# A change to a kernel

A Trainium2 kernel in Tile. Each change is traced through the code before it is run; then its result is given, and at the end why.

## The inputs

From the reference program:

~~~python
D_MODEL = 1024
BATCH = 1
SEQ = 256
DEPTH = 2
CHUNK = 64
SB_BLOCK = 128
EPS = 1e-6
GLA_HEADS = 4
GLA_HEAD_K = 64
GLA_HEAD_V = 128
GLA_DK = GLA_HEADS * GLA_HEAD_K
GLA_DV = GLA_HEADS * GLA_HEAD_V
GLA_GATE_RANK = 16
GLA_GATE_NORMALIZER = 16.0
SB_HEADS = 8
SB_HEAD_DIM = 64
SB_D = SB_HEADS * SB_HEAD_DIM
MIX_WIDTH = GLA_DV + SB_D
IN_WIDTH = 2 * GLA_DK + 2 * GLA_DV + GLA_GATE_RANK + 3 * SB_D
CONV_WIDTH = 31
D_FF = -(-8 * D_MODEL // (3 * 256)) * 256
N_EVEN = (DEPTH + 1) // 2
N_ODD = DEPTH // 2
DEPTH_2 = 1
GRID_W = 64
CTX_LEN = 256
MLA_HEADS = 4
MLA_Q_LORA = 256
MLA_KV_LORA = 128
MLA_NOPE = 128
MLA_ROPE = 64
MLA_V = 128
MLA_WIDTH = MLA_HEADS * MLA_V
ROPE_BASE = 10000.0
ATTN_BLOCK = 128
HG_HEADS = 4
HG_K = 128
HG_V = 64
HG_WIDTH = HG_HEADS * HG_V
HG_CHUNK = 64
FN_GROUPS = 4
FN_GROUP_DIM = 64
FN_WIDTH = FN_GROUPS * FN_GROUP_DIM
MIX_WIDTH_2 = MLA_WIDTH + HG_WIDTH + FN_WIDTH
FFN_HIDDEN = -(-8 * D_MODEL // (3 * 256)) * 256
O_CQ = 0
def setup_inputs(seed=0):
    out = dict(first_inputs(seed))
    for name, value in second_inputs(seed + 1).items():
        if name != "x":
            out[name + "_2"] = value
    return out
def setup_inputs(seed=0):
    import zlib
    import numpy as np
    out = dict(_drawn_inputs(seed))
    spreads = {}
    factors = {'hy_sb_q_norm': 4.834,
     'hy_sb_k_norm': 5.265,
     'cv_b_pw1': 5.537,
     'cv_b_dw': 2.832,
     'cv_ln_b': 5.964,
     'cv_b_pw2': 3.645,
     'ctx_2': 3.852,
     'b_mod_2': 2.721,
     'norm1_g_2': 8.0,
     'norm2_g_2': 16.706,
     'q_norm_g_2': 8.0,
     'kv_norm_g_2': 8.0,
     'hg_norm_g_2': 8.0}
    for name, (base, spread) in spreads.items():
        noise = np.random.default_rng([zlib.crc32(name.encode()), seed]).standard_normal(out[name].shape)
        drawn = base * np.exp(spread * noise) if base else spread * noise
        out[name] = __import__('jax').numpy.asarray(drawn.astype(out[name].dtype))
    for name, factor in factors.items():
        out[name] = (out[name] * factor).astype(out[name].dtype)
    return out
~~~

## The kernel

This version passes the check below. Parts that the changes do not touch are left out, as marked.

~~~python
import math
from contextlib import ExitStack
import numpy as np
import concourse.bass as bass
import concourse.tile as tile
from concourse import mybir
from concourse._compat import with_exitstack
F32 = mybir.dt.float32
F32R = mybir.dt.float32r
U8 = mybir.dt.uint8
AF = mybir.ActivationFunctionType
ALU = mybir.AluOpType
AX = mybir.AxisListType
PSUM = bass.MemoryType.PSUM
P = 128
T = 256
D = 1024
KT = 8
DFF = 2816
FT = DFF // P
EPS = 1e-6
LV = 7
WPRIO = 100
VEC = {}
# ... lines 25 to 32 left out
NVEC = _n
def table(entries):
    tab, n = {}, 0
    for name, w in entries:
        tab[name] = (n, w)
        n += w
    return tab, n
C1, NC1 = table((("ones", 128), ("ident", 128), ("bd64", 128)))
CL, NCL = table((("suf16", 128), ("ind16", 2), ("tri", 128), ("past", 128), ("nones", 128)))
CX, NCX = table((("sufs", 128), ("pres", 128)))
CM, NCM = table((("cm", 1792),))
CF, NCF = table((("cs64", 256), ("ct", 512), ("st", 512)))
CR, NCR = table((("cos", 256), ("sin", 256), ("perm", 128)))
CPE = (3, 4, 5, 6, 7)
NCV = 9 * 31 + 1 + 32 * len(CPE)
XW = T + 2
WARM = 11
RATE = 3
F0A, F0B = 1, 2
BESIDE = "hhkqh0h1h2hhhf3"
KO = (0, 1, 2, 6, 7, 4, 5, 3)
# ... lines 54 to 61 left out
    def put(name, a):
        for key, tab in (("c1", C1), ("cl", CL), ("cx", CX), ("cm", CM), ("cf", CF), ("cr", CR)):
            if name in tab:
                o, w = tab[name]
                c[key][:, o:o + w] = np.asarray(a).reshape(128, w)
# ... lines 67 to 77 left out
        half, slot = divmod(lv + 1, 4)
# ... lines 79 to 128 left out
def pack_b(w, order=None):
    k, n = w.shape
    kt = k // 128
    a = w.reshape(kt, 128, n // 128, 128).transpose(2, 1, 0, 3)
    if order is not None:
        a = a[np.asarray(order)]
    a = a.reshape(-1, 2, 128, kt * 128).transpose(0, 2, 1, 3)
    return np.ascontiguousarray(a.reshape(a.shape[0], 128, 2 * kt * 128))
def pack_a(w, nblk):
    k, n = w.shape
    kt = k // 128
    a = w.reshape(nblk, kt // nblk, 128, n).transpose(0, 2, 1, 3)
    return np.ascontiguousarray(a.reshape(nblk, 128, (kt // nblk) * n))
def pack_down(w):
    a = w.reshape(2, 11, 128, 8, 128).transpose(3, 0, 2, 1, 4)
    return np.ascontiguousarray(a.reshape(16, 128, 11 * 128))
def fm(a):
    return np.ascontiguousarray(a.T.reshape(8, 128, 256).transpose(1, 0, 2).reshape(128, 2048))
def layout(inp):
# ... lines 148 to 151 left out
    def pv(name, a):
        s, w = VEC[name]
        vec[:, s:s + w] = a.reshape(w, 128).T
# ... lines 155 to 210 left out
    o["w_hi"] = pack_a(w[:, 1984:2240], 1)
    o["w_hg"] = pack_b(w[:, 2240:2496])
    o["w_fn"] = pack_b(w[:, 2496:2752])
    wq = g["w_uq_2"][0].reshape(256, 4, 192)
# ... lines 215 to 221 left out
    o["w_o2"] = pack_b(g["w_out_2"][0])
    o["w_gu2"] = pack_b(g["w_gate_up_2"][0], [a for j in range(FT) for a in (j, FT + j)])
    o["w_dn2"] = pack_down(g["w_down_2"][0])
    return o
class Net:
    def __init__(self, ctx, tc, ap, out, stop=None):
        self.ctx, self.tc, self.nc, self.ap, self.out, self.stop = ctx, tc, tc.nc, ap, out, stop
        self.last_mm = {}
        self.act_cls, self.act_pre, self.act_ops = None, None, []
        self.n = 0
        self.paced, self.rate = [], 0
        self.lane, self.turn = None, {"a": 1, "s": 1}
    def name(self, s):
        self.n += 1
        return f"{s}_{self.n}"
    def t(self, pool, shape, tag, dt=F32, bufs=None):
        kw = {} if bufs is None else {"bufs": bufs}
        return pool.tile(list(shape), dt, tag=tag, name=self.name(tag), **kw)
    def ps(self, shape, tag="a"):
        lane = self.lane
        if lane is None:
            self.turn[tag] = lane = 1 - self.turn[tag]
        return self.t(self.pp, shape, f"{tag}{lane}")
    def mm(self, pt, out, lhsT, rhs, start, stop):
        self.last_prod = i = self.nc.tensor.matmul(out, lhsT, rhs, start=start, stop=stop)
        self.order(pt, i)
    def order(self, pt, i):
        key = id(pt)
        prev = self.last_mm.get(key)
        if prev is not None:
            self.after(i, prev[1])
        self.last_mm[key] = (pt, i)
    def tr(self, pt, out, in_):
        k = in_.shape[0]
        i = self.nc.tensor.transpose(out, in_, self.c1("ident")[:k, :k])
        self.order(pt, i)
    def mm3(self, pt, out, a, b, n, ks=None):
        for i, k in enumerate(ks or range(n)):
            ah, al = a(k)
            bh, bl = b(k)
            self.mm(pt, out, ah, bh, i == 0, False)
            self.mm(pt, out, ah, bl, False, False)
            self.mm(pt, out, al, bh, False, i == n - 1)
    def c1(self, name):
        o, w = C1[name]
        return self.c1t[:, o:o + w]
    def cl(self, name):
        o, w = CL[name]
        return self.clt[:, o:o + w]
    def cf(self, name):
        o, w = CF[name]
        return self.cft[:, o:o + w]
    def cr(self, name):
        o, w = CR[name]
        return self.crt[:, o:o + w]
    def v(self, name, j=0, n=1):
        o, w = VEC[name]
        return self.vec[:, o + j:o + j + n]
    def wblk(self, src, cuts=None, prio=WPRIO, after=None):
        f = src.shape[-1]
        with self.tc.high_priority(offset=prio):
            raw = self.t(self.wp, [P, 2048], "wraw", bufs=3)
            self.last_load = i = self.nc.sync.dma_start(out=raw[:, :f], in_=src)
            if after is not None:
                self.after(i, after)
            return self.cutsplit(raw, cuts or [f // 2, f // 2])
    def cutsplit(self, raw, cuts):
        nc = self.nc
        parts, o = [], 0
        for c in cuts:
            h = self.t(self.wp, [P, 1024], "wh", F32R, bufs=3)
            l = self.t(self.wp, [P, 1024], "wl", F32R, bufs=3)
            x = raw[:, o:o + c]
            self.last_hi = nc.scalar.activation(h[:, :c], x, AF.Copy)
            self.last_lo = i = nc.vector.tensor_tensor(l[:, :c], x, h[:, :c].bitcast(F32), op=ALU.subtract)
            parts.append((h, l))
            o += c
            self.pace(i)
        return parts
    def pace(self, i):
        for _ in range(self.rate):
            if not self.paced:
                return
            self.after(self.paced.pop(0)(), i)
    def act(self, out, in_, func, **kw):
        cls = {AF.Exp: "natural_log_exp_and_others", AF.Ln: "natural_log_exp_and_others",
               AF.Silu: "silu_and_others", AF.Sigmoid: "sigmoid_and_others"}[func]
        if self.act_cls != cls:
            p = self.nc.scalar.preload_act_table_set(cls)
            for q in self.act_ops:
                self.after(p, q)
            self.act_cls, self.act_pre, self.act_ops = cls, p, []
        i = self.nc.scalar.activation(out, in_, func, **kw)
        self.after(i, self.act_pre)
        self.act_ops.append(i)
        return i
    def after(self, i, prev):
        self.tc.add_manual_dep(
            i.ins, prev.ins.name,
            mybir.DependencyInfo(mybir.DependencyClass.NoSync, mybir.DependencyReason.DATA),
            reason="order")
    def xtiles(self):
        x = self.xset()
        return [(x[:, k, 0, 0:T], x[:, k, 1, 0:T]) for k in range(KT)]
    def xshift(self, j):
        nc = self.nc
        x = self.xset()
        sh = self.mod[:, j:j + KT].unsqueeze(2).to_broadcast([P, KT, 2])
        nc.scalar.activation(x[:, :, 0, T:XW], sh, AF.Copy)
        nc.vector.tensor_tensor(
            x[:, :, 1, T:XW], sh, x[:, :, 0, T:XW].bitcast(F32), op=ALU.subtract)
        return [[(x[:, k, 0, 0:n], x[:, k, 1, 0:n]) for k in range(KT)] for n in (T, XW)]
    def xset(self):
        x = self.t(self.xp, [P, 2 * KT * XW], "x", F32R)
        return x.rearrange("p (k i t) -> p k i t", k=KT, i=2)
    def col_b(self, w, kt, x, pt, out, ks=None):
        wh, wl = w
        self.mm3(pt, out, lambda k: (wh[:, k * P:(k + 1) * P], wl[:, k * P:(k + 1) * P]),
                 lambda k: x[k], kt, ks)
    def rows_a(self, parts, n, x, tt, pt, out):
        per = KT // len(parts)
        ts = slice(tt * P, (tt + 1) * P)
        self.mm3(pt, out, lambda k: (x[k][0][:, ts], x[k][1][:, ts]),
                 lambda k: tuple(w[:, (k % per) * n:(k % per + 1) * n] for w in parts[k // per]),
                 KT)
    def rstd(self, pt, n, scale, out=None):
        nc = self.nc
        v = self.t(self.tp, [P, 512], "rsv", bufs=1)
        y = self.t(self.tp, [P, 512], "rsy", bufs=1)
        u = self.t(self.tp, [P, 512], "rsu", bufs=1)
        v, y, u = v[:, :n], y[:, :n], u[:, :n]
        nc.vector.tensor_scalar(v, pt, scale, EPS, op0=ALU.mult, op1=ALU.add)
        self.act(u, v, AF.Ln)
        self.act(y, u, AF.Exp, scale=-0.5)
        nc.scalar.activation(u, y, AF.Square)
        nc.vector.tensor_tensor(u, u, v, op=ALU.mult)
        nc.vector.tensor_scalar(u, u, -0.5, 1.5, op0=ALU.mult, op1=ALU.add)
        out = y if out is None else out
        nc.vector.tensor_tensor(out, y, u, op=ALU.mult)
        return out
    def acc_sq(self, k, st, src=None, after=None, fold=True):
        nc = self.nc
        s = self.t(self.tp, [P, T], "sq", bufs=2)
        i = nc.scalar.activation(s, (src or self.h)[k], AF.Square)
        if after is not None:
            self.after(i, after)
        if k and (k < KT - 1 or fold):
            a = self.t(self.tp, [P, T], "sqa", bufs=2)
            nc.gpsimd.tensor_tensor(a, st["acc"][0], s, op=ALU.add)
            s = a
        st["acc"] = [s] if fold or k < KT - 1 else [st["acc"][0], s]
    def norm_rstd(self, st, copy=True):
        self.norm_power(st)
        return self.norm_spread(st, copy)
    def norm_power(self, st, behind=None, after=None):
        nc = self.nc
        sums = st.get("sums")
        if sums is None:
            sums = self.ps([P, 2], "s")
            acc = st["acc"]
            for tt in range(2):
                for a in acc:
                    self.mm(sums, sums[:, tt:tt + 1], a[:, tt * P:(tt + 1) * P], self.ones1,
                            a is acc[0], a is acc[-1])
                    if behind is not None:
                        self.after(self.last_prod, behind)
                        behind = None
        v = self.t(self.tp, [P, 4], "pw", bufs=2)
        i = nc.vector.tensor_scalar(v[:, 0:2], sums, 1.0 / D, EPS, op0=ALU.mult, op1=ALU.add)
        if after is not None:
            self.after(i, after)
        self.last_pow = nc.gpsimd.tensor_tensor(
            v[:, 2:4], v[:, 0:2], self.half.to_broadcast([P, 2]), op=ALU.pow)
        st["tok"] = v[:, 2:4]
    def norm_spread(self, st, copy=True, behind=None):
        nc = self.nc
        pt = self.ps([P, T], "s")
        for tt in range(2):
            self.mm(pt, pt[:, tt * P:(tt + 1) * P],
                    st["tok"][:, tt:tt + 1].to_broadcast([P, P]), self.c1("ident"), True, True)
            if tt == 0 and behind is not None:
                self.after(self.last_prod, behind)
        if not copy:
            return pt
        R = self.t(self.rp, [P, T], "rstd")
        nc.scalar.activation(R, pt, AF.Copy)
        return R
    def split_gain(self, k, gain, x):
        nc = self.nc
        nc.scalar.activation(x[k][0], self.h[k], AF.Copy, scale=gain)
        nc.vector.scalar_tensor_tensor(
            x[k][1], self.h[k], gain, x[k][0].bitcast(F32), op0=ALU.mult, op1=ALU.subtract)
    def setup(self):
        nc, tc, ctx = self.nc, self.tc, self.ctx
        e = ctx.enter_context
        self.cp = e(tc.tile_pool(name="const", bufs=1, reuse_waits="tile"))
        self.wp = e(tc.tile_pool(name="w", bufs=1, reuse_waits="tile"))
        self.xp = e(tc.tile_pool(name="x", bufs=2, reuse_waits="tile"))
        self.tp = e(tc.tile_pool(name="tmp", bufs=2, reuse_waits="tile"))
        self.rp = e(tc.tile_pool(name="rp", bufs=2, reuse_waits="tile"))
        self.pp = e(tc.tile_pool(name="ps", bufs=2, space=PSUM))
# ... lines 423 to 430 left out
        self.tri = self.t(self.cp, [P, 3 * P], "trir", F32R)
        ones = self.t(self.cp, [P, P], "ones")
        nc.vector.memset(ones, 1.0)
        pt = self.ps([P, P], "s")
# ... lines 435 to 438 left out
        self.ones, self.ones1 = ones, ones[:, 0:1]
# ... lines 440 to 450 left out
    def mixer0(self):
        nc, tc = self.nc, self.tc
        with ExitStack() as ctx:
            mp = ctx.enter_context(tc.tile_pool(name="m0", bufs=1, reuse_waits="tile"))
            t2 = ctx.enter_context(tc.tile_pool(name="m0t", bufs=2, reuse_waits="tile"))
# ... lines 456 to 460 left out
            def half(j, i):
                self.split_sb(self.first[:, (2 * j + i) * 512:(2 * j + i + 1) * 512],
                              [w[:, i * 512:(i + 1) * 512] for w in parts[j]])
# ... lines 464 to 473 left out
            with tc.tile_pool(name="sq0", bufs=1, reuse_waits="tile") as sp:
# ... lines 475 to 491 left out
            R = self.norm_spread(st)
# ... lines 493 to 630 left out
            S = {}
# ... lines 632 to 648 left out
            for dt in range(2):
# ... lines 650 to 662 left out
                nc.vector.scalar_tensor_tensor(
                    o, o, self.v("gla"), y, op0=ALU.mult, op1=ALU.mult)
                go.append(o)
            gr = []
            for b in range(2):
                sb_pair(2 + b)
                w = self.wblk(self.ap["w_gr"][b])
                for j in range(2):
                    pt = self.ps([P, T])
                    self.col_b(w[j], KT, x, pt, pt)
                    g = self.t(t2, [P, T], f"gr{j}")
                    nc.vector.tensor_tensor(g, pt, R, op=ALU.mult)
                    gr.append(g)
            for i, g in enumerate(gr):
                self.act(g, g, AF.Silu)
                nc.vector.tensor_tensor(
# ... lines 679 to 682 left out
            X = self.xtiles()
            for b in range(4):
                w = self.wblk(self.ap["w_o"][b])
                for j in range(2):
                    pt = self.ps([P, T])
                    self.col_b(w[j], KT, oX, pt, pt, (4, 5, 6, 7, 0, 1, 2, 3))
                    k = b * 2 + j
                    nc.vector.tensor_tensor(self.h[k], pt, self.h[k], op=ALU.add)
# ... lines 691 to 693 left out
    def split_ps(self, pt, x):
        nc = self.nc
        nc.scalar.activation(x[0], pt, AF.Copy)
        nc.vector.tensor_tensor(x[1], pt, x[0].bitcast(F32), op=ALU.subtract)
    def split_sb(self, a, x):
        nc = self.nc
        nc.scalar.activation(x[0], a, AF.Copy)
        nc.vector.tensor_tensor(x[1], a, x[0].bitcast(F32), op=ALU.subtract)
    def ffn(self, x, st, wgu, wdn, finish, fill=None, shift=False):
        nc, tc = self.nc, self.tc
        with ExitStack() as ctx:
            hp = ctx.enter_context(tc.tile_pool(name="hid", bufs=1, reuse_waits="tile"))
            hid = []
            for f in range(FT):
                w = self.wblk(self.ap[wgu][f])
                n = XW if shift else T
                pg = self.ps([P, n])
                self.col_b(w[0], KT, x, pg, pg)
                if f == 0:
                    self.norm_power(st, self.last_prod)
                pu = self.ps([P, n])
                self.col_b(w[1], KT, x, pu, pu)
                if f == 0:
                    R = self.norm_spread(st, behind=self.last_prod)
                g = self.t(self.tp, [P, T], "ffg", bufs=3)
                nc.vector.tensor_tensor(g, pg[:, 0:T], R, op=ALU.mult)
                if shift:
                    b = self.t(self.tp, [P, 2], "ffb", bufs=3)
                    nc.vector.tensor_copy(b[:, 0:1], pg[:, T:T + 1])
                    self.act(g, g, AF.Silu, bias=b[:, 0:1])
                    u = self.t(self.tp, [P, T], "ffy")
                    nc.vector.tensor_tensor(u, pu[:, 0:T], R, op=ALU.mult)
                    nc.vector.tensor_copy(b[:, 1:2], pu[:, T:T + 1])
                    nc.vector.scalar_tensor_tensor(
                        g, u, b[:, 1:2], g, op0=ALU.add, op1=ALU.mult)
                else:
                    self.act(g, g, AF.Silu)
                    nc.vector.tensor_tensor(g, g, pu, op=ALU.mult)
                hx = (self.t(hp, [P, T], f"hh{f}", F32R), self.t(hp, [P, T], f"hl{f}", F32R))
                self.split_sb(g, hx)
                hid.append(hx)
                if fill is not None:
                    fill(f)
            for k in range(KT):
                ws = []
                for i in range(2):
                    parts = self.wblk(self.ap[wdn][2 * k + i], [6 * P, 5 * P])
                    ws += [(parts[f // 6], f % 6) for f in range(11)]
                pt = self.ps([P, T])
                self.mm3(pt, pt,
                         lambda f: tuple(w[:, ws[f][1] * P:(ws[f][1] + 1) * P] for w in ws[f][0]),
                         lambda f: hid[f], FT)
                finish(k, pt, R)
                if fill is not None:
                    fill(FT + k)
    def ffn_first(self, x, st, l, nxt, fill=None):
        nc = self.nc
        st2 = {}
        if nxt:
            X = W = self.xtiles()
        else:
            X, W = self.xshift(0)
        def finish(k, pt, R):
            y = self.t(self.tp, [P, T], "ffy")
            nc.vector.tensor_tensor(y, pt, R, op=ALU.mult)
            nc.vector.tensor_tensor(self.h[k], self.h[k], y, op=ALU.add)
            self.split_gain(k, self.v(nxt, k) if nxt else self.G1[:, k:k + 1], X)
            self.acc_sq(k, st2)
        self.ffn(x, st, f"w_gu{l}", f"w_dn{l}", finish, fill)
        return W, st2
    def mixer1(self, x, st, keep):
        nc, tc = self.nc, self.tc
        with ExitStack() as ctx:
            mp = ctx.enter_context(tc.tile_pool(name="m1", bufs=1, reuse_waits="tile"))
            t2 = ctx.enter_context(tc.tile_pool(name="m1t", bufs=2, reuse_waits="tile"))
            dp = ctx.enter_context(tc.tile_pool(name="m1d", bufs=2, space=bass.MemoryType.DRAM))
            wdw, dmask = self.wcv[:, 0:8 * 31], self.wcv[:, 8 * 31:9 * 31 + 1]
            wdp = self.wcv[:, 9 * 31 + 1:NCV].rearrange("p (a b) -> p a b", b=32)
            cx = self.t(mp, [P, NCX], "cx")
            nc.gpsimd.dma_start(out=cx, in_=self.ap["cx"])
            nc.scalar.activation(self.tri[:, 0:2 * P], cx, AF.Copy)
            nc.scalar.activation(self.tri[:, 2 * P:], self.ones, AF.Copy)
            us = []
            self.rate = RATE
            late = []
            for c in range(KT):
                w = self.wblk(self.ap["w_pw1"][c])
                pa = self.ps([P, T])
                self.col_b(w[0], KT, x, pa, pa)
                if c == 0:
                    self.norm_power(st, self.last_prod)
                pb = self.ps([P, T])
                self.col_b(w[1], KT, x, pb, pb)
                if c == 0:
                    R = self.norm_spread(st, behind=self.last_prod)
                a = self.t(t2, [P, 2, T], "cva", bufs=1)
                nc.vector.tensor_tensor(a[:, 0, :], pa, R, op=ALU.mult)
                nc.vector.tensor_tensor(a[:, 1, :], pb, R, op=ALU.mult)
                self.act(a[:, 1, :], a[:, 1, :], AF.Sigmoid, bias=self.v("bpw1", 8 + c))
                u = self.t(t2, [P, 32 + T], "cvu") if c in CPE else self.t(mp, [P, 32 + T], f"cvu{c}")
                nc.gpsimd.memset(u[:, 0:30], 0.0)
                nc.gpsimd.memset(u[:, 30 + T:], 0.0)
                nc.vector.scalar_tensor_tensor(
                    u[:, 30:30 + T], a[:, 0, :], self.v("bpw1", c), a[:, 1, :],
                    op0=ALU.add, op1=ALU.mult)
                o = self.t(mp, [P, T], f"cvo{c}")
                us.append(o)
                while late:
                    late.pop(0)()
                if c in CPE:
                    late.append(self.conv_pe(c, u, o, wdp[:, CPE.index(c), :], dmask, t2, dp))
                else:
                    self.paced += self.conv_ve(c, u, o, wdw)
            pieces = self.ctx_rest = self.ctx_part(mp, keep)
            while late:
                late.pop(0)()
            next(pieces)
            while self.paced:
                self.paced.pop(0)()
            next(pieces)
            pmu = self.ps([P, T], "s")
            acc = us[CPE[0]]
            for c in CPE[1:-2] + tuple(c for c in range(KT) if c not in CPE) + CPE[-2:-1]:
                a = self.t(self.tp, [P, T], "sqa", bufs=2)
                nc.gpsimd.tensor_tensor(a, acc, us[c], op=ALU.add)
                acc = a
            self.mm(pmu, pmu, self.c1("ones"), acc, True, False)
            self.mm(pmu, pmu, self.c1("ones"), us[CPE[-1]], False, True)
            mu = self.t(mp, [P, T], "cmu")
            nc.scalar.activation(mu, pmu, AF.Copy, scale=1.0 / D)
            pv = self.ps([P, T], "s")
            for c in range(KT):
# ... lines 826 to 828 left out
                if 0 < c < 6:
                    a = self.t(self.tp, [P, T], "sqa", bufs=2)
                    nc.gpsimd.tensor_tensor(a, acc, sq, op=ALU.add)
                    sq = a
                acc = sq
                if c >= 5:
                    self.mm(pv, pv, self.c1("ones"), sq, c == 5, c == KT - 1)
            y = self.rstd(pv, T, 1.0 / D, self.t(mp, [P, T], "cvr"))
            xs = self.xtiles()
# ... lines 838 to 844 left out
            X = self.xtiles()
            for b in range(4):
                w = self.wblk(self.ap["w_pw2"][b])
                for j in range(2):
                    k = b * 2 + j
                    pt = self.ps([P, T])
                    self.col_b(w[j], KT, xs, pt, pt)
                    nc.vector.scalar_tensor_tensor(
                        self.h[k], pt, self.v("bpw2", k), self.h[k], op0=ALU.add, op1=ALU.add)
# ... lines 854 to 856 left out
    def conv_ve(self, c, u, o, wdw):
        nc = self.nc
        def tap(i):
            x, w = u[:, i:i + T], wdw[:, c * 31 + i:c * 31 + i + 1]
            if i == 0:
                return nc.vector.tensor_scalar(
                    o, x, w, self.v("bdw", c), op0=ALU.mult, op1=ALU.add)
            return nc.vector.scalar_tensor_tensor(o, x, w, o, op0=ALU.mult, op1=ALU.add)
        return [lambda i=i: tap(i) for i in range(31)]
# ... lines 866 to 877 left out
        def products():
            pt = self.ps([P, T], "s")
            for i in range(8):
                for q in range(4):
                    self.mm(pt, pt[q * 32:(q + 1) * 32, :], wd[:, q * 8 + i, :],
                            g[:, q, 4 * i:4 * i + T], i == 0, i == 7)
            nc.scalar.activation(o, pt, AF.Identity, bias=self.v("bdw", c))
        return products
    def mods(self, p, j0, j1, with_ctx):
# ... lines 887 to 894 left out
        raw = [None]
        def some(slot):
            left = {0: FT + 4, 16: FT + KT, 40: FT}[j0] - slot
            if left <= 0:
                return
            for j, i, m in todo[:1 if slot < FT else -(-len(todo) // left)]:
                todo.pop(0)
                if i == 0:
                    raw[0] = self.t(p, [P, D], "wm", bufs=2)
                    nc.sync.dma_start(out=raw[0], in_=self.ap["w_mod"][j])
                jk = raw[0] if i == n - 1 else self.t(p, [P, D], "mjunk", bufs=1)
                self.after(nc.vector.tensor_tensor_reduce(
                    jk, raw[0], cb[:, i, :], 1.0, 0.0, ALU.mult, ALU.add, m[:, j:j + 1]),
                    self.last_lo)
# ... lines 909 to 920 left out
    def modulated(self, src, R, G, sh, X=None, ks=range(KT)):
        nc = self.nc
        X = X or self.xtiles()
        for k in ks:
            n = self.t(self.tp, [P, T], "ffy")
            nc.vector.scalar_tensor_tensor(
                n, src[k], G[:, k:k + 1], R, op0=ALU.mult, op1=ALU.mult)
            nc.scalar.activation(X[k][0], n, AF.Identity, bias=sh[:, k:k + 1])
            nc.vector.scalar_tensor_tensor(
                X[k][1], n, sh[:, k:k + 1], X[k][0].bitcast(F32), op0=ALU.add, op1=ALU.subtract)
        return X
    def lower_bounds(self):
        nc = self.nc
        x = self.t(self.cp, [P, 3, 8], "lbx")
        nc.gpsimd.dma_start(out=x[:, 0], in_=self.ap["lbp"])
        self.tc.keep_in_program_order(
            nc.vector.tensor_tensor(x[:, 1], x[:, 0], x[:, 0], op=ALU.subtract))
        self.act(x[:, 1], x[:, 1], AF.Exp)
        nc.vector.reciprocal(x[:, 2], x[:, 1])
        nc.vector.tensor_tensor(x[:, 1], x[:, 1], x[:, 2], op=ALU.mult)
        nc.vector.tensor_tensor(x[:, 0], x[:, 1], x[:, 1], op=ALU.subtract)
        dp = self.ctx.enter_context(
            self.tc.tile_pool(name="lbd", bufs=1, space=bass.MemoryType.DRAM))
        self.lbd = self.t(dp, [P, 8], "lbd")
        nc.gpsimd.dma_start(out=self.lbd, in_=x[:, 0])
    def load_bounds(self, p, d):
        lb = self.t(p, [P, 512], f"lb{d}")
        row = self.lbd.rearrange("p a -> (p a)")[d * 512:(d + 1) * 512].unsqueeze(0)
        self.nc.gpsimd.dma_start(out=lb, in_=row.to_broadcast([P, 512]))
        return lb
    def gates(self, lb, k, la):
        nc = self.nc
        nc.vector.scalar_tensor_tensor(la, k, 1.0, lb, op0=ALU.subtract, op1=ALU.mult)
        nc.vector.tensor_tensor(la, k, la, op=ALU.subtract)
        nc.vector.tensor_scalar(k, la, -1.0, 1.0, op0=ALU.mult, op1=ALU.add)
        self.act(la, la, AF.Ln)
    def kdecayed(self, terms, k, out):
        nc = self.nc
        pt = self.ps([P, 512], "a")
        n = len(terms)
        for i, (tr, lh, ll) in enumerate(terms):
            m = self.tri[:, tr * P:(tr + 1) * P]
            self.mm(pt, pt, m, lh, i == 0, False)
            self.mm(pt, pt, m, ll, False, i == n - 1)
        e = self.t(self.tp, [P, 512], "kde", bufs=1)
        self.act(e, pt, AF.Exp)
        nc.vector.tensor_tensor(out, k, e, op=ALU.mult)
    def kv_raw(self, x, kpe, rope, ck):
        nc = self.nc
        w = self.wblk(self.ap["w_ck"][0])
        pt = self.ps([P, T])
        self.col_b(w[0], KT, x, pt, pt)
        nc.scalar.activation(ck, pt, AF.Copy)
        pt = self.ps([P, T])
        self.col_b(w[1], KT, x, pt, pt)
        if rope:
            self.rope(pt, kpe)
        else:
            nc.scalar.activation(kpe, pt, AF.Copy)
    def kv_norm(self, ck):
        nc = self.nc
        sq = self.t(self.tp, [P, T], "sq", bufs=2)
        nc.scalar.activation(sq, ck, AF.Square)
        p2 = self.ps([P, T], "s")
        self.mm(p2, p2, self.c1("ones"), sq, True, True)
        y = self.rstd(p2, T, 1.0 / P)
        nc.vector.scalar_tensor_tensor(ck, ck, self.v("kvg"), y, op0=ALU.mult, op1=ALU.mult)
        cx = (self.t(self.tp, [P, T], "ckh", F32R, bufs=1),
              self.t(self.tp, [P, T], "ckl", F32R, bufs=1))
        self.split_sb(ck, cx)
        return cx
    def kv_up(self, cx, kT, vt):
        nc = self.nc
        (wh, wl), = self.wblk(self.ap["w_ukv"][0], [1024])
        for h in range(4):
            pt = self.ps([P, T])
            self.mm3(pt, pt, lambda k: (wh[:, h * P:(h + 1) * P], wl[:, h * P:(h + 1) * P]),
                     lambda k: cx, 1)
            nc.scalar.activation(kT[:, h, :], pt, AF.Copy)
        for tt in range(2):
            pt = self.ps([P, 512])
            ts = slice(tt * P, (tt + 1) * P)
            self.mm3(pt, pt, lambda k: (cx[0][:, ts], cx[1][:, ts]),
                     lambda k: (wh[:, 512:1024], wl[:, 512:1024]), 1)
            nc.scalar.activation(vt[tt], pt, AF.Copy)
    def rope(self, pt, out):
        nc = self.nc
        a = self.t(self.tp, [P, T], "ffy")
        nc.scalar.activation(a, pt, AF.Copy)
        p2 = self.ps([P, T], "s")
        self.mm(p2, p2, self.cr("perm"), a, True, True)
        b = self.t(self.tp, [P, T], "ffg", bufs=3)
        nc.vector.tensor_tensor(b, p2, self.cr("sin"), op=ALU.mult)
        nc.vector.tensor_tensor(a, a, self.cr("cos"), op=ALU.mult)
        nc.vector.tensor_tensor(out, a, b, op=ALU.add)
    def logits(self, src, X, k, raw=False):
        wb = self.wblk(self.ap[src][0]) + self.wblk(self.ap[src][1])
        for tt in range(2):
            pt = self.ps([P, 512])
            self.rows_a(wb, 512, X, tt, pt, pt)
            if raw:
                self.nc.scalar.activation(k[tt], pt, AF.Copy)
            else:
                self.act(k[tt], pt, AF.Sigmoid)
    def hg_inputs(self, X, vi):
        w = self.wblk(self.ap["w_hi"][0])
        for tt in range(2):
            pt = self.ps([P, T])
            self.rows_a(w, 256, X, tt, pt, pt)
            self.nc.scalar.activation(vi[tt], pt, AF.Copy)
    def ctx_x(self, p, slot):
        nc = self.nc
        s0 = FT - KT
        if slot == s0:
            self.wcv = self.t(self.tp, [P, 512], "kde", bufs=1)[:, 0:NCV]
            nc.gpsimd.dma_start(out=self.wcv, in_=self.ap["w_cv"])
        if slot == s0 - 2:
            self.xcw = self.t(p, [P, 2048], "xc")
            nc.sync.dma_start(out=self.xcw, in_=self.ap["ctxT"])
            self.xc = [self.xcw[:, k * T:(k + 1) * T] for k in range(KT)]
            self.xst = {}
        if s0 <= slot < FT:
            self.acc_sq(slot - s0, self.xst, self.xc, self.last_hi)
        if slot == FT:
            self.lower_bounds()
            self.xcr = self.norm_rstd(self.xst)
        if slot == FT + 3:
            self.xct = self.xtiles()
        if FT + 3 <= slot < FT + 7:
            i = slot - FT - 3
            self.modulated(self.xc, self.xcr, self.Gc, self.cmod, self.xct, (2 * i, 2 * i + 1))
    def ctx_part(self, p, keep):
        X = self.xct
        vi = [self.t(keep, [P, 256], f"cvi{tt}") for tt in range(2)]
        lb = [self.load_bounds(keep, d) for d in range(2)]
        k = [[self.t(keep, [P, 512], f"cgk{d}{tt}") for tt in range(2)] for d in range(2)]
        ck = self.t(p, [P, T], "cck")
        self.kv_raw(X, self.kpec, False, ck)
        self.hg_inputs(X, vi)
        yield
        cx = self.kv_norm(ck)
        yield
        self.logits("w_hff", X, k[0], True)
        self.logits("w_hfb", X, k[1], True)
        yield
        for d in range(2):
            for tt in range(2):
                self.act(k[d][tt], k[d][tt], AF.Sigmoid)
        yield
        for d in range(2):
            lp = []
            for tt in range(2):
                la = self.t(self.tp, [P, 512], "rsv", bufs=1)
                self.gates(lb[d], k[d][tt], la)
                x = (self.t(keep, [P, 512], f"clh{tt}", F32R),
                     self.t(keep, [P, 512], f"cll{tt}", F32R))
                self.split_sb(la, x)
                lp.append(x)
            yield
            for tt in range(2):
                terms = [(d,) + lp[tt]]
                if tt == d:
                    terms.append((2,) + lp[1 - tt])
                self.kdecayed(terms, k[d][tt], k[d][tt])
            yield
            pt = self.ps([P, 256], "s")
            for h in range(4):
                for tt in range(2):
                    self.mm(pt, pt[:, h * 64:(h + 1) * 64], k[d][tt][:, h * P:(h + 1) * P],
                            vi[tt][:, h * 64:(h + 1) * 64], tt == 0, tt == 1)
            self.nc.vector.tensor_copy(self.s0[d], pt)
        yield
        self.kv_up(cx, self.kTc, self.vtc)
        yield
    def mixer2(self, X0, st):
        nc, tc = self.nc, self.tc
        with ExitStack() as ctx:
            def pool(name, bufs=1):
                return ctx.enter_context(tc.tile_pool(name=name, bufs=bufs, reuse_waits="tile"))
            p = self.bp = pool("b2")
            self.kT = self.t(p, [P, 4, T], "kT")
            self.kpe = self.t(p, [P, T], "kpe")
            self.vt = [self.t(p, [P, 512], f"vt{i}") for i in range(2)]
            both = [(d, tt) for d in range(2) for tt in range(2)]
            self.lf = {k: tuple(self.t(p, [P, 512], f"l{i}{k[0]}{k[1]}", F32R) for i in "hl")
                       for k in both}
            self.hk = [self.t(p, [P, 2, 4, P], f"hk{tt}") for tt in range(2)]
            self.vi = [self.t(p, [P, 256], f"xvi{tt}") for tt in range(2)]
            self.st = [self.t(p, [P, 256], f"st{d}") for d in range(2)]
            self.hqT = self.t(p, [P, 2, 4, P], "hqT")
            self.hgs = self.t(p, [P, 2, 2, P], "hgs")
            self.qn = self.t(p, [P, 4, T], "qn")
            self.qp = self.t(p, [P, 2, T], "qp")
            self.crt = self.t(p, [P, NCR], "cr")
            self.after(nc.gpsimd.dma_start(out=self.crt, in_=self.ap["cr"]), self.last_pow)
            ck = self.t(p, [P, T], "xck")
            cq = self.t(p, [P, 2, T], "xcq")
            zT = self.t(p, [P, 2, T], "xzT")
            mp = pool("lm")
            X = self.xtiles()
            with tc.tile_pool(name="gt", bufs=1, reuse_waits="tile") as gp:
                parts = self.hg_project(X0, st, X, gp)
                next(parts)
                self.kv_raw(X, self.kpe, True, ck)
                for w_, dst in (("w_cq", cq), ("w_fn", zT)):
                    w = self.wblk(self.ap[w_][0])
                    for j in range(2):
                        pt = self.ps([P, T])
                        self.col_b(w[j], KT, X, pt, pt)
                        nc.scalar.activation(dst[:, j, :], pt, AF.Copy)
                cx = self.kv_norm(ck)
                next(parts)
            oX = self.xtiles()
# ... lines 1134 to 1137 left out
            beside = {
                "k": lambda: self.kv_up(cx, self.kT, self.vt),
                "q": lambda: self.queries(cqx),
                "f": lambda: self.fourier(zT, oX),
            }
            for do in BESIDE:
                if do == "h":
                    self.lane = 1
                    next(pieces)
                else:
                    self.lane = 0
                    if do in beside:
                        beside[do]()
                    else:
                        self.attend(t2, int(do), oX[int(do)])
            self.lane = None
            return self.mix_out2(oX)
    def hg_project(self, X0, st, X, gp):
        nc = self.nc
        lb = [self.load_bounds(gp, d) for d in range(2)]
        ks = []
        todo = [(0, 1), (2, 3), (4, 5), (6, 7)]
        dst = [self.hqT[:, :, h, :] for h in range(4)] + [self.hgs[:, :, j, :] for j in range(2)]
        wait = []
        def finish(pt, out, R):
            g = self.t(self.tp, [P, T], "ffg", bufs=3)
            nc.vector.tensor_tensor(g, pt[:, 0:T], R, op=ALU.mult)
            c = self.t(self.tp, [P, 2], "ffb", bufs=3)
            nc.vector.tensor_copy(c[:, 0:1], pt[:, T:T + 1])
            self.act(out, g.rearrange("p (a b) -> p a b", a=2), AF.Silu, bias=c[:, 0:1])
            if todo:
                self.modulated(self.h, R, self.G1, self.mod, X, todo.pop(0))
        for i in range(6):
            if i % 2 == 0:
                w = self.wblk(self.ap["w_hq"][i // 2] if i < 4 else self.ap["w_hg"][0])
            pt = self.ps([P, XW])
            self.col_b(w[i % 2], KT, X0, pt, pt)
            wait.append((pt, dst[i]))
            if i == 0:
                self.norm_power(st, self.last_prod)
                continue
            if i == 1:
                R = self.norm_spread(st, behind=self.last_prod)
            while wait:
                finish(*wait.pop(0), R)
        for d, src in ((0, "w_hff"), (1, "w_hfb")):
            k = [self.t(gp, [P, 512], f"xgk{d}{tt}") for tt in range(2)]
            self.logits(src, X, k)
            ks.append(k)
        self.hg_inputs(X, self.vi)
        tot = {}
        for d in range(2):
            for tt in range(2):
                if tt == d:
                    tot[d] = la = self.t(gp, [P, 512], f"la{d}")
                else:
                    la = self.t(self.tp, [P, 512], ("rsv", "rsu")[d], bufs=1)
                self.gates(lb[d], ks[d][tt], la)
                self.split_sb(la, self.lf[d, tt])
        yield
        for d in range(2):
            for tt in range(2):
                pk = self.ps([P, 512], "a")
                for h in range(4):
                    self.tr(pk, pk[:, h * P:(h + 1) * P], ks[d][tt][:, h * P:(h + 1) * P])
                nc.scalar.activation(
                    self.hk[tt][:, d].rearrange("p a b -> p (a b)"), pk, AF.Copy)
        for d in range(2):
            pt = self.ps([P, 4], "s")
            for h in range(4):
                self.mm(pt, pt[:, h:h + 1], tot[d][:, h * P:(h + 1) * P], self.ones1, True, True)
            dec = self.t(gp, [P, 4], "dec")
            self.act(dec, pt, AF.Exp)
            k = ks[d][d]
            self.kdecayed([(d,) + self.lf[d, d]], k, k)
            pt = self.ps([P, 256], "s")
# ... lines 1214 to 1222 left out
    def queries_norm(self, cq, p):
        nc = self.nc
        pt = self.ps([P, T], "s")
        for j in range(2):
            sq = self.t(self.tp, [P, T], "sq", bufs=2)
            nc.scalar.activation(sq, cq[:, j, :], AF.Square)
            self.mm(pt, pt, self.c1("ones"), sq, j == 0, j == 1)
        y = self.rstd(pt, T, 1.0 / 256)
        cqx = []
# ... lines 1232 to 1239 left out
    def queries(self, cqx):
        nc = self.nc
        wq = self.wblk(self.ap["w_uq"][0])
        for c in range(6):
            pt = self.ps([P, T])
            self.mm3(pt, pt, lambda k: tuple(w[:, c * P:(c + 1) * P] for w in wq[k]),
                     lambda k: cqx[k], 2)
            if c < 4:
                nc.scalar.activation(self.qn[:, c, :], pt, AF.Copy)
            else:
                self.rope(pt, self.qp[:, c - 4, :])
# ... lines 1251 to 1280 left out
    def mix_out2(self, oX):
        nc = self.nc
        st = {}
        X, W = self.xshift(24)
        for b in range(4):
            w = self.wblk(self.ap["w_o2"][b])
            for j in range(2):
                k = b * 2 + j
                pt = self.ps([P, T])
                self.col_b(w[j], KT, oX, pt, pt, KO)
                nc.vector.scalar_tensor_tensor(
                    self.h[k], pt, self.mod[:, 16 + k:17 + k], self.h[k],
                    op0=ALU.mult, op1=ALU.add)
                self.split_gain(k, self.G2[:, k:k + 1], X)
                self.acc_sq(k, st)
        return W, st
# ... lines 1297 to 1324 left out
    def hgrn(self, mp, ep, oX):
# ... lines 1326 to 1338 left out
        for tt in range(2):
            q = self.hqT[:, tt]
            k = self.hk[tt]
            for hp in range(2):
                h2 = slice(hp * 2, hp * 2 + 2)
                S = self.t(ep, [P, 2, P], "S", bufs=2)
# ... lines 1345 to 1414 left out
        ks = bass.AP(k.tensor, k.offset + hp * 2 * P, kd)
# ... lines 1416 to 1425 left out
        pt = self.ps([P, 2, P], "s")
# ... lines 1427 to 1430 left out
    def ffn2(self, X, st):
        nc = self.nc
        st2 = {}
        def finish(k, pt, R):
            nc.vector.scalar_tensor_tensor(
                self.h[k], pt, self.mod[:, 40 + k:41 + k], self.h[k], op0=ALU.mult, op1=ALU.add)
            self.acc_sq(k, st2, fold=False)
            nc.scalar.activation(self.h[k], self.h[k], AF.Copy, scale=self.v("fing", k))
        with self.tc.tile_pool(name="mods2", bufs=1, reuse_waits="tile") as p:
            self.ffn(X, st, "w_gu2", "w_dn2", finish,
                     lambda f: self.fill_mods(p, f, 40, 48, False), True)
        R = self.norm_rstd(st2, False)
# ... lines 1443 to 1448 left out
    def dump(self):
        for k in range(KT):
            self.nc.sync.dma_start(out=self.out[:, k * T:(k + 1) * T], in_=self.h[k])
    def run(self):
        tc = self.tc
        self.setup()
        X, st = self.mixer0()
        if self.stop == "m0":
            return self.dump()
        with tc.tile_pool(name="mods0", bufs=1, reuse_waits="tile") as p:
# ... lines 1459 to 1462 left out
        with tc.tile_pool(name="keep", bufs=1, reuse_waits="tile") as keep:
# ... lines 1464 to 1466 left out
            with tc.tile_pool(name="mods1", bufs=1, reuse_waits="tile") as p:
# ... lines 1468 to 1471 left out
        X, st = self.mixer2(X, st)
# ... lines 1473 to 1475 left out
    def fill_mods(self, p, f, j0, j1, with_ctx):
        f0 = {0: F0A, 16: F0B, 40: 4}[j0]
        if f == f0:
            self.some_mods = self.mods(p, j0, j1, with_ctx)
        if f >= f0:
            self.some_mods(f)
@with_exitstack
def network(ctx, tc, ap, out, stop=None):
    Net(ctx, tc, ap, out, stop).run()
def kernel(**inputs):
# ... lines 1486 to 1491 left out
    for name, a in layout(inputs).items():
        arrays[f"in_{name}"] = a
        ap[name] = nc.dram_tensor(
            f"in_{name}", a.shape, _mybir.dt.from_np(a.dtype), kind="ExternalInput").ap()
    out = nc.dram_tensor("out", (P, KT * T), F32, kind="ExternalOutput").ap()
# ... lines 1497 to 1502 left out
~~~

## The check

Each version is built for the chip and then run in the instruction-level simulator with its race detector on. The run must end, and the outputs must be finite and agree with the reference within bounds. A version can fail by a data race, a semaphore race, a deadlock, NaN or inf, wrong values, a read of memory that it has not written, or a refusal by the build. The simulator fills memory that was never written with NaN and refuses most reads of bytes that still belong to an earlier tile. Tile gives a tile its slot at its first write; tiles of one tag take their slots in the order in which the code first writes them, while other ready work may be reordered; a deadlock over slots is found when the kernel is built.

## Change 1, to the kernel above

~~~diff
--- before.py
+++ after.py
@@ -256,12 +256,14 @@
         i = self.nc.tensor.transpose(out, in_, self.c1("ident")[:k, :k])
         self.order(pt, i)
     def mm3(self, pt, out, a, b, n, ks=None):
-        for i, k in enumerate(ks or range(n)):
+        ks = list(ks or range(n))
+        head, tail = (len(ks) == n or k == e for k, e in ((ks[0], 0), (ks[-1], n - 1)))
+        for i, k in enumerate(ks):
             ah, al = a(k)
             bh, bl = b(k)
-            self.mm(pt, out, ah, bh, i == 0, False)
+            self.mm(pt, out, ah, bh, head and i == 0, False)
             self.mm(pt, out, ah, bl, False, False)
-            self.mm(pt, out, al, bh, False, i == n - 1)
+            self.mm(pt, out, al, bh, False, tail and i == len(ks) - 1)
     def c1(self, name):
         o, w = C1[name]
         return self.c1t[:, o:o + w]
@@ -338,6 +340,18 @@
         wh, wl = w
         self.mm3(pt, out, lambda k: (wh[:, k * P:(k + 1) * P], wl[:, k * P:(k + 1) * P]),
                  lambda k: x[k], kt, ks)
+    def first_pair(self, w, x, st, n):
+        pts = []
+        for ks in (range(KT - 1), (KT - 1,)):
+            for j in range(2):
+                if len(pts) < 2:
+                    pts.append(self.ps([P, n]))
+                pt, (wh, wl) = pts[j], w[j]
+                self.mm3(pt, pt, lambda k: (wh[:, k * P:(k + 1) * P], wl[:, k * P:(k + 1) * P]),
+                         lambda k: x[k], KT, ks)
+            if len(ks) > 1:
+                self.norm_power(st, self.last_prod)
+        return pts, self.norm_spread(st, behind=self.last_prod)
     def rows_a(self, parts, n, x, tt, pt, out):
         per = KT // len(parts)
         ts = slice(tt * P, (tt + 1) * P)
@@ -707,14 +721,13 @@
             for f in range(FT):
                 w = self.wblk(self.ap[wgu][f])
                 n = XW if shift else T
-                pg = self.ps([P, n])
-                self.col_b(w[0], KT, x, pg, pg)
                 if f == 0:
-                    self.norm_power(st, self.last_prod)
-                pu = self.ps([P, n])
-                self.col_b(w[1], KT, x, pu, pu)
-                if f == 0:
-                    R = self.norm_spread(st, behind=self.last_prod)
+                    (pg, pu), R = self.first_pair(w, x, st, n)
+                else:
+                    pg = self.ps([P, n])
+                    self.col_b(w[0], KT, x, pg, pg)
+                    pu = self.ps([P, n])
+                    self.col_b(w[1], KT, x, pu, pu)
                 g = self.t(self.tp, [P, T], "ffg", bufs=3)
                 nc.vector.tensor_tensor(g, pg[:, 0:T], R, op=ALU.mult)
                 if shift:
@@ -770,22 +783,19 @@
             wdw, dmask = self.wcv[:, 0:8 * 31], self.wcv[:, 8 * 31:9 * 31 + 1]
             wdp = self.wcv[:, 9 * 31 + 1:NCV].rearrange("p (a b) -> p a b", b=32)
             cx = self.t(mp, [P, NCX], "cx")
-            nc.gpsimd.dma_start(out=cx, in_=self.ap["cx"])
-            nc.scalar.activation(self.tri[:, 0:2 * P], cx, AF.Copy)
-            nc.scalar.activation(self.tri[:, 2 * P:], self.ones, AF.Copy)
             us = []
             self.rate = RATE
             late = []
             for c in range(KT):
                 w = self.wblk(self.ap["w_pw1"][c])
-                pa = self.ps([P, T])
-                self.col_b(w[0], KT, x, pa, pa)
                 if c == 0:
-                    self.norm_power(st, self.last_prod)
-                pb = self.ps([P, T])
-                self.col_b(w[1], KT, x, pb, pb)
-                if c == 0:
-                    R = self.norm_spread(st, behind=self.last_prod)
+                    (pa, pb), R = self.first_pair(w, x, st, T)
+                    self.after(nc.gpsimd.dma_start(out=cx, in_=self.ap["cx"]), self.last_pow)
+                else:
+                    pa = self.ps([P, T])
+                    self.col_b(w[0], KT, x, pa, pa)
+                    pb = self.ps([P, T])
+                    self.col_b(w[1], KT, x, pb, pb)
                 a = self.t(t2, [P, 2, T], "cva", bufs=1)
                 nc.vector.tensor_tensor(a[:, 0, :], pa, R, op=ALU.mult)
                 nc.vector.tensor_tensor(a[:, 1, :], pb, R, op=ALU.mult)
@@ -807,6 +817,8 @@
             pieces = self.ctx_rest = self.ctx_part(mp, keep)
             while late:
                 late.pop(0)()
+            nc.scalar.activation(self.tri[:, 0:2 * P], cx, AF.Copy)
+            nc.scalar.activation(self.tri[:, 2 * P:], self.ones, AF.Copy)
             next(pieces)
             while self.paced:
                 self.paced.pop(0)()
@@ -946,7 +958,8 @@
     def load_bounds(self, p, d):
         lb = self.t(p, [P, 512], f"lb{d}")
         row = self.lbd.rearrange("p a -> (p a)")[d * 512:(d + 1) * 512].unsqueeze(0)
-        self.nc.gpsimd.dma_start(out=lb, in_=row.to_broadcast([P, 512]))
+        i = self.nc.gpsimd.dma_start(out=lb, in_=row.to_broadcast([P, 512]))
+        self.after(i, self.last_pow)
         return lb
     def gates(self, lb, k, la):
         nc = self.nc
@@ -1043,7 +1056,9 @@
             self.acc_sq(slot - s0, self.xst, self.xc, self.last_hi)
         if slot == FT:
             self.lower_bounds()
-            self.xcr = self.norm_rstd(self.xst)
+            self.norm_power(self.xst, self.last_prod)
+        if slot == FT + 1:
+            self.xcr = self.norm_spread(self.xst, behind=self.last_prod)
         if slot == FT + 3:
             self.xct = self.xtiles()
         if FT + 3 <= slot < FT + 7:
@@ -1112,7 +1127,6 @@
             self.qn = self.t(p, [P, 4, T], "qn")
             self.qp = self.t(p, [P, 2, T], "qp")
             self.crt = self.t(p, [P, NCR], "cr")
-            self.after(nc.gpsimd.dma_start(out=self.crt, in_=self.ap["cr"]), self.last_pow)
             ck = self.t(p, [P, T], "xck")
             cq = self.t(p, [P, 2, T], "xcq")
             zT = self.t(p, [P, 2, T], "xzT")
@@ -1154,11 +1168,9 @@
             return self.mix_out2(oX)
     def hg_project(self, X0, st, X, gp):
         nc = self.nc
-        lb = [self.load_bounds(gp, d) for d in range(2)]
         ks = []
         todo = [(0, 1), (2, 3), (4, 5), (6, 7)]
         dst = [self.hqT[:, :, h, :] for h in range(4)] + [self.hgs[:, :, j, :] for j in range(2)]
-        wait = []
         def finish(pt, out, R):
             g = self.t(self.tp, [P, T], "ffg", bufs=3)
             nc.vector.tensor_tensor(g, pt[:, 0:T], R, op=ALU.mult)
@@ -1167,19 +1179,19 @@
             self.act(out, g.rearrange("p (a b) -> p a b", a=2), AF.Silu, bias=c[:, 0:1])
             if todo:
                 self.modulated(self.h, R, self.G1, self.mod, X, todo.pop(0))
-        for i in range(6):
-            if i % 2 == 0:
-                w = self.wblk(self.ap["w_hq"][i // 2] if i < 4 else self.ap["w_hg"][0])
-            pt = self.ps([P, XW])
-            self.col_b(w[i % 2], KT, X0, pt, pt)
-            wait.append((pt, dst[i]))
-            if i == 0:
-                self.norm_power(st, self.last_prod)
-                continue
-            if i == 1:
-                R = self.norm_spread(st, behind=self.last_prod)
-            while wait:
-                finish(*wait.pop(0), R)
+        for b in range(3):
+            w = self.wblk(self.ap["w_hq"][b] if b < 2 else self.ap["w_hg"][0])
+            if b == 0:
+                pts, R = self.first_pair(w, X0, st, XW)
+                self.after(nc.gpsimd.dma_start(out=self.crt, in_=self.ap["cr"]), self.last_pow)
+                lb = [self.load_bounds(gp, d) for d in range(2)]
+            for j in range(2):
+                if b:
+                    pt = self.ps([P, XW])
+                    self.col_b(w[j], KT, X0, pt, pt)
+                else:
+                    pt = pts[j]
+                finish(pt, dst[b * 2 + j], R)
         for d, src in ((0, "w_hff"), (1, "w_hfb")):
             k = [self.t(gp, [P, 512], f"xgk{d}{tt}") for tt in range(2)]
             self.logits(src, X, k)
~~~

### Trace

1. The hunks, in order.
 - `mm3`: start and stop flags depend on `head` and `tail`, so one product can span two calls.
 - `first_pair`: new. Two "a" PSUM tiles, k = 0..6 for both, `norm_power`, k = 7 for both, then `norm_spread`.
 - `ffn`: trip f = 0 uses it.
 - `mixer1`: trip c = 0 uses it. The `cx` DMA moves behind it, and the two writes of `self.tri` move after the c loop.
 - `load_bounds`: an order edge behind `last_pow`.
 - `ctx_x`: power at slot FT, spread at FT + 1.
 - `mixer2` and `hg_project`: the `crt` DMA and the `lb` loads move behind `first_pair`; the six-trip loop becomes three trips of two.

2. `mm3` for old callers. With `ks=None, n=8`, the list is 0..7, so `len(ks) == n` makes both flags true: start at i = 0, stop at i = 7, as before. `(4, 5, 6, 7, 0, 1, 2, 3)` and `KO` have length 8, so they start on k = 4 and k = 0 and stop on the last entry. `n = 1` (`kv_up`), `n = 2` (`queries`) and `n = 22` (`ffn` down) have full length too. The generator unpacks to exactly two values.

3. `mm3` for the split. `range(7)`: head is `0 == 0`, true; tail is `6 == 7`, false, so 21 matmuls run with start only on the first and no stop. `(7,)`: head is `7 == 0`, false; tail is `7 == 7`, true. The three matmuls of k = 7 all have start false, and the last has stop. That is 24 products per tile, one start, one stop. The lambdas over `wh` and `wl` are called inside the same `mm3`, before j rebinds them.

4. Question: can something clear the bits of an open product between k = 6 and k = 7? The Trainium skill's PSUM page says a start matmul clears its whole 2 KiB bank on the quadrants it writes, so two open groups in one bank would lose a sum. Here `pts.append(self.ps([P, n]))` runs twice, in the first round only, and with `lane` None the turn gives a0 and a1 in some order. The power matmuls write an "s" tile. Tags a0, a1, s0, s1 with two buffers fill eight banks, and PSUM tiles are padded to a bank. XW = 258 columns is 1032 bytes, inside one bank. The tiles lie in separate banks: each group keeps its bits.

5. Could the k = 7 matmul run before k = 6 of its tile? `order` chains every matmul of one tile by `id(pt)`, and `last_mm` holds `pt`, so the id stays unique. The second call passes the same `pts[j]`, and the chain carries over. Matmuls complete in program order on TensorE.

6. Cycles among the edges. `norm_power(st, self.last_prod)` gets the last k = 6 matmul of the second tile; its first sum waits behind it. Then k = 7 updates `last_prod`, and `norm_spread(behind=...)` waits behind that. Every edge points to an earlier traced instruction. `x[7]` is written by the previous stage's splits, and the accumulated squares come from `h`; neither needs this R. Weight slots: `w[0]` and `w[1]` hold two of three "wh" and "wl" slots until k = 7; the next block's second part waits for them, and nothing in `first_pair` needs that block. No cycle of slots forms.

7. `ffn` readers: `(pg, pu), R` unpacks the two-element list. `pg[:, T:T + 1]` is read only under `shift`, where n = 258 and both tiles are written over all 258 columns. Trips f = 1..21 allocate and multiply as before.

8. `mixer1`: who reads `cx` or `tri` early? `cx` is now written by DMA after `first_pair`, and its only printed reader is the copy into `self.tri`, traced after the loop. `tri` columns 0..255 and 256..383 are written before `next(pieces)`; the printed reader in this stage is `kdecayed`, reached several yields later. A read in the loop would find `self.tri` not yet written; the printed loop has none. The opening lines of `conv_pe` are left out, and its printed products read `wd` and `g`.

9. `load_bounds`: `last_pow` and the DMA are both on gpsimd. In `ctx_part` it is the pow of this mixer's trip c = 0; in `hg_project` that of its own `first_pair`. Both exist earlier, and the DRAM read of `lbd` still follows its write by tracked dependency.

10. `ctx_x`. At FT (22), after `finish(0)`, `last_prod` is the last down matmul of k = 0. `norm_power` reads `xst["acc"]`, an "sqa" tile with two slots. `finish(0)` takes "sq" but no "sqa"; `finish(1)` takes the other "sqa"; `finish(2)` needs the slot back, after the sums behind k = 0 have run. No loop there. `tok` sits in "pw" (two slots), and nothing printed allocates "pw" before slot 23. At 23, `xcr` takes the second "rstd" slot beside the ffn's R, as before, and its first reader is slot 25. The caller's fill lambda is left out, but slots 25 to 28 must already reach this method one by one, so nothing printed suggests 23 is skipped.

11. `mixer2`: does anything read `crt` before its DMA? `rope` reads "perm", "sin" and "cos" from `kv_raw`, traced after `next(parts)`. That first `next` runs `hg_project` through its first yield, which includes the b = 0 DMA. The edge uses this stage's `last_pow`. `lb` is assigned in b = 0 and read by `gates` after all three trips. The tiles sit in one-buffer pools under their own tags, so a later first write displaces nothing.

12. Three-trip loop: b = 0 gives dst[0] and dst[1] from `pts`; b = 1 uses `w_hq[1]` for dst[2] and dst[3]; b = 2 uses `w_hg[0]` for dst[4] and dst[5]. Old i = 0..5 chose the same blocks. `todo` has four entries, popped by the first four finishes, so X is complete before `logits`. `X0` needs 258 columns; `ffn_first` without `nxt` returns the wide W. The removed `wait` list has no printed reader left.

13. Space: no new tile or size appears; only first writes move.

14. Weighing: the riskiest new access is the k = 7 accumulation into a tile left open across the power matmuls. Separate banks, the flags of step 3 and the chain in `order` close it. The moved loads all precede their printed readers. Left-out lines of `conv_pe` and `run` carry the remaining doubt. The forecast is that this version passes.

Verdict before the run: it passes the check (chance of passing: 86 in 100).

### Result

The version passed the check.

## Why change 1 passed

A near version read memory that it had not written, or went out of bounds:

~~~text
RuntimeError: Attempt to read data for psum tensor a1_1319_7976 (id: 234) accessed memory that's potentially conflicting with
  - a1_1283_7754 (line 239, id: 229)
~~~

From that version to this one:

~~~diff
--- before.py
+++ after.py
@@ -258,10 +258,11 @@
     def mm3(self, pt, out, a, b, n, ks=None):
         ks = list(ks or range(n))
+        head, tail = (len(ks) == n or k == e for k, e in ((ks[0], 0), (ks[-1], n - 1)))
         for i, k in enumerate(ks):
             ah, al = a(k)
             bh, bl = b(k)
-            self.mm(pt, out, ah, bh, i == 0 and k != n - 1, False)
+            self.mm(pt, out, ah, bh, head and i == 0, False)
             self.mm(pt, out, ah, bl, False, False)
-            self.mm(pt, out, al, bh, False, i == len(ks) - 1 and (len(ks) == n or k == n - 1))
+            self.mm(pt, out, al, bh, False, tail and i == len(ks) - 1)
     def c1(self, name):
         o, w = C1[name]
~~~

The delicate place is the start flag in `mm3`, now that one product may span two calls. The near version wrote `i == 0 and k != n - 1`. That keeps the second call of `first_pair`, `ks = (7,)` with n = 8, from starting afresh. It also removes the start where a whole product has one step: `kv_up` passes n = 1, so k = 0 equals n - 1, and its three matmuls all carry start false. They accumulate into a bank whose bytes are still an earlier tile's.

The message reports such a read, psum tensor `a1_1319_7976` against `a1_1283_7754`. It names no instruction; `kv_up` is likely, being the one printed caller that the old condition breaks.

This version computes `head` as `len(ks) == n or k == e`. For `kv_up`, 1 == 1 gives true and the start returns. `range(7)` starts at 0, so it is true; `(7,)` is false. The stop conditions agree in both versions, so the start is the only difference.

The rule comes from the skill's PSUM page (a group whose first matmul lacks the flag accumulates onto old data where the bit is set) and from the message. The effect on a chip is not run.

The trace in hindsight. The forecast was right. Step 2 decided it: "`n = 1` (`kv_up`)" has full length, so start stays true, which is exactly the case that the near version lost. Step 3 closed the split calls, 21 + 3 = 24 products with one start and one stop. The weighing named the open product at k = 7 as the riskiest access, while the near version broke at the start flag. Step 8 rested on left-out lines of `conv_pe`, step 10 on the left-out fill lambda, and step 12 on `run` for which call feeds `X0`; the pass settles these for the simulator.

To carry over. When a matmul helper's start flag is rewritten so that a product can span calls, evaluate the new condition for every caller's n and order, the one-step product included.
